# A change to a kernel

A Trainium2 kernel in raw Bass. Each change is traced through the code before it is run; then its result is given, and at the end why.

## The inputs

From the reference program:

~~~python
D_MODEL = 1024
BATCH = 1
SEQ = 256
DEPTH = 1
N_META = 16
N_HEADS = 16
N_KV_HEADS = 4
HEAD_DIM = 64
Q_PER_KV = N_HEADS // N_KV_HEADS
Q_DIM = N_HEADS * HEAD_DIM
KV_DIM = N_KV_HEADS * HEAD_DIM
WINDOW = 128
ATT_BLOCK = 128
N_BUCKETS = 32
MAX_DISTANCE = 128
SSM_EXPAND = 2
D_INNER = SSM_EXPAND * D_MODEL
SSM_HEAD_DIM = 64
N_SSM_HEADS = D_INNER // SSM_HEAD_DIM
N_GROUPS = 4
HEADS_PER_GROUP = N_SSM_HEADS // N_GROUPS
D_STATE = 128
CONV_WIDTH = 4
CONV_DIM = D_INNER + 2 * N_GROUPS * D_STATE
CHUNK = 128
DT_MIN = 0.001
DT_MAX = 0.1
N_EXPERTS = 32
TOP_K = 4
D_FF = D_MODEL
SWIGLU_ALPHA = 1.702
SWIGLU_LIMIT = 7.0
MOE_BLOCK = 256
N_BRANCHES = 2
EPS = 1e-5
IN_SIZES = (Q_DIM, KV_DIM, KV_DIM, D_INNER, CONV_DIM, N_SSM_HEADS, N_BRANCHES * D_MODEL)
IN_DIM = sum(IN_SIZES)
kernel_name = "hybrid_swa_ssd_moe_block"
_drawn_inputs = setup_inputs
def setup_inputs(seed: int = 0) -> dict:
    key = jax.random.key(seed)
    ks = jax.random.split(key, 24)
    def nrm(k, shape, scale):
        return jax.random.normal(k, shape, jnp.float32) * scale
    def gain(k, shape):
        return 1.0 + nrm(k, shape, 0.02)
    dt0 = jnp.exp(jax.random.uniform(ks[8], (DEPTH, N_SSM_HEADS), jnp.float32)
                  * (math.log(DT_MAX) - math.log(DT_MIN)) + math.log(DT_MIN))
    return {
        "x": nrm(ks[0], (BATCH, SEQ, D_MODEL), 1.0),
        "meta_tokens": nrm(ks[1], (N_META, D_MODEL), 1.0),
        "rel_bias": nrm(ks[2], (N_BUCKETS, N_HEADS), 0.5),
        "norm_mix_g": gain(ks[3], (DEPTH, D_MODEL)),
        "w_in": nrm(ks[4], (DEPTH, D_MODEL, IN_DIM), D_MODEL ** -0.5),
        "attn_sinks": nrm(ks[5], (DEPTH, N_HEADS), 0.5),
        "conv_w": nrm(ks[6], (DEPTH, CONV_WIDTH, CONV_DIM), CONV_WIDTH ** -0.5),
        "conv_b": nrm(ks[7], (DEPTH, CONV_DIM), 0.01),
        "dt_bias": dt0 + jnp.log(-jnp.expm1(-dt0)),
        "a_log": jnp.log(jax.random.uniform(ks[9], (DEPTH, N_SSM_HEADS), jnp.float32, 1.0, 16.0)),
        "d_skip": gain(ks[10], (DEPTH, N_SSM_HEADS)),
        "ssm_norm_g": gain(ks[11], (DEPTH, D_INNER)),
        "w_attn_br": nrm(ks[12], (DEPTH, Q_DIM, D_MODEL), Q_DIM ** -0.5),
        "w_ssm_br": nrm(ks[13], (DEPTH, D_INNER, D_MODEL), D_INNER ** -0.5),
        "w_out": nrm(ks[14], (DEPTH, D_MODEL, D_MODEL), D_MODEL ** -0.5),
        "norm_ffn_g": gain(ks[15], (DEPTH, D_MODEL)),
        "w_router": nrm(ks[16], (DEPTH, D_MODEL, N_EXPERTS), D_MODEL ** -0.5),
        "b_router": nrm(ks[17], (DEPTH, N_EXPERTS), 0.01),
        "w_exp_in": nrm(ks[18], (DEPTH, N_EXPERTS, D_MODEL, 2 * D_FF), D_MODEL ** -0.5),
        "b_exp_in": nrm(ks[19], (DEPTH, N_EXPERTS, 2 * D_FF), 0.01),
        "w_exp_out": nrm(ks[20], (DEPTH, N_EXPERTS, D_FF, D_MODEL), D_FF ** -0.5),
        "b_exp_out": nrm(ks[21], (DEPTH, N_EXPERTS, D_MODEL), 0.01),
        "norm_final_g": gain(ks[22], (D_MODEL,)),
    }
def setup_inputs(seed=0):
    import zlib
    import numpy as np
    out = dict(_drawn_inputs(seed))
    spreads = {}
    factors = {'attn_sinks': 8.0, 'b_exp_in': 8.0, 'b_exp_out': 8.0, 'norm_final_g': 2.83}
    for name, (base, spread) in spreads.items():
        noise = np.random.default_rng([zlib.crc32(name.encode()), seed]).standard_normal(out[name].shape)
        drawn = base * np.exp(spread * noise) if base else spread * noise
        out[name] = jnp.asarray(drawn.astype(out[name].dtype))
    for name, factor in factors.items():
        out[name] = (out[name] * factor).astype(out[name].dtype)
    return out
~~~

## The kernel

This version passes the check below. Parts that the changes do not touch are left out, as marked.

~~~python
import math
from contextlib import ExitStack
import numpy as np
import concourse.bass as bass
from concourse import mybir
F32 = mybir.dt.float32
BF16 = mybir.dt.bfloat16
U32 = mybir.dt.uint32
I32 = mybir.dt.int32
ALU = mybir.AluOpType
ACT = mybir.ActivationFunctionType
AX = mybir.AxisListType.X
P = 128
D = 1024
KT = D // P
META = 16
SEQ = 256
NT = META + SEQ
BLK = 128
HEADS, KV, HD = 16, 4, 64
NB, MAXD, WINDOW = 32, 128, 128
# ... lines 22 to 31 left out
EPS = 1e-5
ALPHA, LIMIT = 1.702, 7.0
COL_Q, COL_K, COL_V, COL_Z = 0, 1024, 1280, 1536
# ... lines 35 to 41 left out
FSLOTS = 7
# ... lines 43 to 45 left out
VL = 400
# ... lines 47 to 60 left out
class Chain:
    def __init__(self, eng, sem, base=0):
        self.eng, self.sem, self.base, self.n = eng, sem, base, 0
    def link(self, ins):
        self.n += 1
        ins.then_inc(self.sem, 1)
        self.eng.wait_ge(self.sem, self.base + self.n)
def hybrid_layer(nc, x, meta, rel, g_mix, w_in, sinks, conv_w, conv_b, dt_bias, a_log, d_skip, g_ssm,
                 w_att, w_ssm, w_out, g_ffn, w_rt, b_rt, w1, b1, w2, b2, g_fin, c_sq, c_oh, out):
    ctx = ExitStack()
    with ctx:
        def sb(name, shape, dt=F32):
            return ctx.enter_context(nc.sbuf_tensor(name, shape, dt))
        def sem(name):
            return ctx.enter_context(nc.semaphore(name))
        ring = sb("ring", [P, SLOTS, SLOT])
        squares = sb("squares", [P, 5, P])
        ident, tri_le, tri_gt, ones, iota2 = (squares[:, i, :] for i in range(5))
# ... lines 79 to 81 left out
        cols = sb("cols", [P, 152])
        col_cw, col_cb = cols[:, 0:96], cols[:, 96:120]
        col_gmix, col_gffn, col_gssm = cols[:, 120:128], cols[:, 128:136], cols[:, 136:152]
        dtb, alog, dskip, brt = (sb(n, [P, 32]) for n in ("dtb", "alog", "dskip", "brt"))
        sink_nat, sink_p = sb("sink_nat", [P, HEADS]), sb("sink_p", [P, HEADS])
        half_neg = sb("half_neg", [P, 8])
        ssq, rstd = sb("ssq", [P, 8]), sb("rstd", [P, 8])
        dts = sb("dts", [P, 7, 96])
# ... lines 90 to 92 left out
        tab = sb("tab", [NB + 1, 2, HEADS])
# ... lines 94 to 105 left out
        uT = at(0, KT, NT)
# ... lines 107 to 110 left out
        R = 11520
        qT = at(R, KT, SEQ)
        kT = at(R + 2048, KV // 2, NT)
        vTC = at(R + 3136, 3, KV * HD)
        toep = at(R + 3904, HEADS, LK)
        xin = at(R + 3904, 3, D)
        dtT = at(6400, NT)
        logit = at(R + 10560, 2, 2, LK)
        ohs = at(R + 10560, 2, VL)
        avec = at(R + 11360, 2, VL)
        pT = at(R + 12224, 2, 640)
# ... lines 122 to 146 left out
        upart = at(R + 10240, 3, 2, D, dt=BF16)
# ... lines 148 to 153 left out
        s2 = at(5760, SEQ)
        gwt = at(6016, 2, P)
        usel = at(R + 4096, KT, CAP)
# ... lines 157 to 162 stand in the diff
        wtok = at(SM + 176, 2, 40)
        ident3 = at(SM + 256, 40)
        ofl = at(SM + 296, 8)
# ... lines 166 to 175 left out
        gfin, fin = odd_bufs[0][:, 0:D], odd_bufs[0][:, D:3 * D].rearrange("p (c d) -> p c d", c=2)
        bank = [ctx.enter_context(nc.psum_tensor(f"bank{i}", [P, 512], F32)) for i in range(8)]
        bias_rows = nc.dram_tensor("bias_rows", (HEADS, 2, VL), F32, kind="Internal").ap()
        slot_loaded = [sem(f"slot_loaded{i}") for i in range(SLOTS)]
# ... lines 180 to 186 stand in the diff
        zeros_set, sq_done, ssq_ready, rstd_ready, un_ready, acc_final, tail_chain = (sem(n) for n in (
            "zeros_set", "sq_done", "ssq_ready", "rstd_ready", "un_ready", "acc_final", "tail_chain"))
        tile_ready, tile_saved = sem("tile_ready"), sem("tile_saved")
        rows_T, cols_saved, tab_ready, avec_ready, avec_saved = (sem(n) for n in (
            "rows_T", "cols_saved", "tab_ready", "avec_ready", "avec_saved"))
        a_ready, cum_ready, decay_ready, alog_exp, nabs_ready, dt_exp = (sem(n) for n in (
            "a_ready", "cum_ready", "decay_ready", "alog_exp", "nabs_ready", "dt_exp"))
        qk_ready, logit_done, max_ready, exp_ready, p_ready, pt_ready, ptm_saved, ptb_saved, pv_ready, ya_saved = (
            sem(n) for n in ("qk_ready", "logit_done", "max_ready", "exp_ready", "p_ready", "pt_ready",
                             "ptm_saved", "ptb_saved", "pv_ready", "ya_saved"))
        conv_ready, csig_ready, xs_ready, tr_ready, tr_saved, xdec0_ready, st0_ready, st0_saved, z_ready, z_saved = (
            sem(n) for n in ("conv_ready", "csig_ready", "xs_ready", "tr_ready", "tr_saved", "xdec0_ready",
                             "st0_ready", "st0_saved", "z_ready", "z_saved"))
        au_ready, seg_ready, e_ready, m_ready, y_ready, y_done, yn_ready = (sem(n) for n in (
            "au_ready", "seg_ready", "e_ready", "m_ready", "y_ready", "y_done", "yn_ready"))
        gate_ready, gate_saved, branch_used, gsig_ready, m_done, h_ready, h_done = (sem(n) for n in (
            "gate_ready", "gate_saved", "branch_used", "gsig_ready", "m_done", "h_ready", "h_done"))
        u2_ready, u2_saved, lg_ready, b2_cleared, topexp_in, topexp_ready, mask_ready, rank_ready, up_done, resid_done = (
            sem(n) for n in ("u2_ready", "u2_saved", "lg_ready", "b2_cleared", "topexp_in", "topexp_ready", "mask_ready", "rank_ready", "up_done", "resid_done",
                             ))
        b1_ready, flag_ready, hid_ready = sem("b1_ready"), sem("flag_ready"), sem("hid_ready")
        g_ready, gat_ready, s2_ready, s2_saved, usel_ready, glu_ready, esig_ready, hs_ready, hT_ready, hT_saved = (
            sem(n) for n in ("g_ready", "gat_ready", "s2_ready", "s2_saved", "usel_ready", "glu_ready",
                             "esig_ready", "hs_ready", "hT_ready", "hT_saved"))
        b_ready, gw_ready, ye_saved, last_sc_ready, fin_ready = (sem(n) for n in (
            "b_ready", "gw_ready", "ye_saved", "last_sc_ready", "fin_ready"))
        def cols_of(w, c0, kt=KT, k0=0, n=256):
            return w[k0 * P:(k0 + kt) * P, c0:c0 + n].rearrange("(k p) c -> p k c", p=P)
        def slot_view(s, *shape):
            names = "abc"[:len(shape)]
            return ring[:, s, 0:int(np.prod(shape))].rearrange(
                f"p ({' '.join(names)}) -> p {' '.join(names)}", **{names[i]: shape[i] for i in range(len(shape))})
        chunks = []
        def add(*parts):
# ... lines 221 to 238 stand in the diff
        cz = [[add((lambda s: slot_view(s, 4, 512), cols_of(w_in, COL_Z + 512 * n, kt=4, k0=4 * h, n=512)))
               for h in range(2)] for n in range(4)]
        w_att_v = w_att.rearrange("(j h r d) c -> h j d r c", j=2, h=2, r=4)
        def att_branch_chunk(dp):
            parts = []
            for half in range(2):
                for j in range(2):
                    parts.append((lambda s, half=half, j=j: slot_view(s, KT, 256)[64 * half:64 * half + 64, 4 * j:4 * j + 4, :],
                                  w_att_v[half, j, :, :, 256 * dp:256 * dp + 256]))
            return add(*parts)
        ca = [att_branch_chunk(dp) for dp in range(2)]
        cs = []
        for dp in range(4):
            if dp >= 2:
                ca.append(att_branch_chunk(dp))
            cs.append([add((K8, cols_of(w_ssm, 256 * dp, k0=k0))) for k0 in (0, 8)])
        co = [add((lambda s: slot_view(s, 2, 1024), cols_of(w_out, 0, kt=2, k0=2 * i, n=1024))) for i in range(4)]
        FRONT = len(chunks)
        loaded_at, seen = [], [0] * SLOTS
        for n, parts in enumerate(chunks):
            seen[n % FSLOTS] += 16 * len(parts)
# ... lines 260 to 269 stand in the diff
        def branch_chunk(j):
            dp, bi = branch_order[j]
            return (ca[dp], *cs[dp])[bi]
# ... lines 273 to 281 stand in the diff
            for n in pair:
                released[n] = (z_ready, 2 * i + 2)
        for dp in range(4):
            for n in cg[dp]:
                released[n] = (gate_ready, 2 * dp + 2)
            for bi, n in enumerate((ca[dp], *cs[dp])):
                released[n] = (branch_used, branch_order.index((dp, bi)) + 1)
        for n in co:
            released[n] = (h_ready, 2)
# ... lines 291 to 310 left out
            src += [w2_v[ahead:][one, h].rearrange("e p f -> p (e f)") for h in range(2)]
            return src
        G_PASS, EXP = E + 2, E + 1
# ... lines 314 to 322 stand in the diff
                    dst = dst.rearrange("p (c f) -> p c f", c=2)
                sp.dma_start(dst, src).then_inc(loaded, 16)
            sources = expert_sources(0), expert_sources(1)
            for n, parts in enumerate(chunks):
                if n == ca[0] + FSLOTS + 1:
                    sp.wait_ge(y_done, 8)
                    for i in range(2):
                        fetch(i, sources[0][i], 0)
                if n == co[0]:
                    sp.wait_ge(tile_ready, T_END)
                    fetch(2, sources[0][2], 0)
                if n >= FSLOTS:
                    sp.wait_ge(*released[n - FSLOTS])
                for dst, src in parts:
                    sp.dma_start(dst(n % FSLOTS), src).then_inc(slot_loaded[n % FSLOTS], 16)
            def first_experts():
                sp.wait_ge(branch_used, 12)
                fetch(3, sources[0][3], 0)
                fetch(4, sources[0][4], 0)
                sp.wait_ge(m_done, 8)
                fetch(5, sources[0][5], 0)
                sp.wait_ge(h_ready, 2)
                for i in range(3):
                    fetch(i, sources[1][i], 1)
                sp.wait_ge(lg_ready, 1)
                fetch(3, sources[1][3], 1)
            def doubled(sources, odd, used):
                for i in DOUBLED:
                    sp.wait_ge(slot_used, used + (i + 1))
                    fetch(i, sources[i], odd)
            def single(sources, odd, used):
                for i in range(DOUBLED.stop, PARTS):
                    sp.wait_ge(slot_used, used + (i + 1))
# ... lines 356 to 372 left out
            sp.wait_ge(flag_ready, 1)
            more = sp.value_load(ofl[0:1, 0:1].bitcast(I32), min_val=0, max_val=1)
            with sp.If(more):
# ... lines 376 to 383 left out
                sp.wait_ge(slot_used, PASSES * E * PARTS - PARTS + 1)
            sp.wait_ge(slot_used, E * PARTS - PARTS + 1)
            sp.dma_start(gfin, bass.AP(g_fin.tensor, 0, [[0, P], [1, D]])).then_inc(gfin_in, 16)
            for c in range(2):
                sp.wait_ge(fin_ready, c + 1)
                sp.dma_start(out[c * P:(c + 1) * P, :], fin[:, c, :]).then_inc(out_done, 16)
# ... lines 390 to 404 stand in the diff
            pool.dma_start(wdt[:, :, :], cols_of(w_in, COL_DT, n=SH)).then_inc(vec_in, 16)
            pool.dma_start(wrt[:, :, :].rearrange("p (s k) e -> p s k e", k=2), w_rt.rearrange("(s p k) e -> p s k e", p=P, k=2)).then_inc(vec_in, 16)
# ... lines 407 to 413 stand in the diff
                pool.dma_start(toep[:, :, 0:META], toeplitz(0, 0, META)).then_inc(toep_in, 16)
                pool.dma_start(toep[:, :, META:NT], toeplitz(META, 1, SEQ)).then_inc(toep_in, 16)
                pool.dma_start(toep[:, :, NT:NT + META], toeplitz(BLK, 0, META)).then_inc(toep_in, 16)
                pool.dma_start(toep[:, :, NT + META:LK], toeplitz(BLK + META, 1, BLK)).then_inc(toep_in, 16)
            for n in range(1, 7):
                rsqrt(n)
                if n == 2:
                    pool.wait_ge(y_done, 8)
                    pool.dma_start(xres, x.rearrange("(c p) d -> p c d", p=P)).then_inc(xres_in, 16)
                    pool.wait_ge(tile_ready, T_END)
# ... lines 424 to 431 left out
                    for half in range(2):
                        pool.dma_start(ysb[CAP * half:CAP * half + E, :], b2[:, 512 * half:512 * half + 512]).then_inc(b2_in, 16)
        @block.scalar
# ... lines 435 to 461 stand in the diff
            def tile(p):
                act.wait_ge(tile_ready, p + 1)
# ... lines 464 to 474 stand in the diff
                if i == 4:
                    saved(sc.activation(dtT[0:SH, :], tile(T_DT)[0:SH, 0:NT], ACT.Copy))
                saved(sc.activation(qT[:, i, ::-1], tile(T_Q[i])[:, 0:SEQ], ACT.Copy))
                if i == 4:
                    b = tile(T_DTT)
                    ch.link(sc.activation(dts[0:META, 2, 0:SH], b[0:META, 0:SH], ACT.Copy))
                    saved(sc.activation(dts[:, 2, SH:3 * SH], b[:, SH:3 * SH], ACT.Copy))
            act.wait_ge(vec_in, 7 * 16)
            sc.activation(dts[:, 6, 0:SH], alog[:, :], ACT.Exp).then_inc(alog_exp, 1)
            act.wait_ge(nabs_ready, 1)
            sc.activation(dts[:, 4, :], dts[:, 3, :], ACT.Exp).then_inc(dt_exp, 1)
# ... lines 486 to 504 left out
            def att_save_y(t):
                act.wait_ge(pv_ready, t + 1)
                sc.activation(yaT[:, t, :].rearrange("p (c q) -> p c q", c=2)[:, :, ::-1],
                              bank[7][:, 0:SEQ].rearrange("p (c q) -> p c q", c=2), ACT.Copy).then_inc(ya_saved, 1)
            def gate_save(d):
                act.wait_ge(gate_ready, d + 1)
                sc.activation(gsig[:, d, :], bank[2 + d % 2][:, :], ACT.Copy).then_inc(gate_saved, 1)
# ... lines 512 to 531 left out
            def conv_tr(i):
# ... lines 533 to 537 left out
                if i < 4:
                    ch.link(sc.activation(bTC[0:META, 0, i * P:(i + 1) * P], b[0:META, 0:P], ACT.Copy))
                    sc.activation(bTC[:, 1, i * P:(i + 1) * P], b[:, P:2 * P], ACT.Copy).then_inc(tr_saved, 1)
                else:
# ... lines 542 to 545 left out
                    sc.activation(xTC[:, :, j * P:(j + 1) * P],
                                  b[:, P:3 * P].rearrange("p (c n) -> p c n", c=2), ACT.Copy).then_inc(tr_saved, 1)
            def st0_save(g):
                act.wait_ge(st0_ready, g + 1)
                sc.activation(hst[:, g, :], bank[6][:, :], ACT.Copy).then_inc(st0_saved, 1)
            def z_evict(it):
# ... lines 552 to 556 left out
                sc.activation(ztmp[:, it % 2, :], z_bank(it)[:, :], ACT.Copy).then_inc(z_saved, 1)
# ... lines 558 to 590 left out
            for i in range(16):
                act.wait_ge(tile_ready, T_Y + i + 1)
                saved(sc.activation(yT[:, i, :], bank[4 + i % 4][:, 0:SEQ], ACT.Copy,
                                    scale=col_gssm[:, i:i + 1]))
# ... lines 595 to 613 left out
            def s2_save(n):
                act.wait_ge(s2_ready, n + 1)
                sc.activation(s2, bank[6][:, 0:SEQ], ACT.Copy).then_inc(s2_saved, 1)
            def expert(t):
                for half in range(2):
                    act.wait_ge(glu_ready, t * 2 + half + 1)
                    sc.activation(sig[:, half, :], glu[:, half, :], ACT.Sigmoid, scale=ALPHA).then_inc(esig_ready, 1)
                s2_save(t + 1)
                for half in range(2):
                    act.wait_ge(hT_ready, t * 2 + half + 1)
                    sc.activation(hT[:, half, :, :], bank[4 + half][:, 0:256].rearrange("p (b n) -> p b n", b=2),
                                  ACT.Copy).then_inc(hT_saved, 1)
                act.wait_ge(slot_used, t * PARTS + PARTS)
                sc.activation(ysb, bank[6][:, :], ACT.Copy).then_inc(ye_saved, 1)
            act.wait_ge(s2_ready, 1)
            sc.activation(s2[:, 0:P], bank[6][:, 0:P], ACT.Copy).then_inc(ye_saved, 1)
            sc.activation(s2[:, P:SEQ], bank[6][:, P:SEQ], ACT.Copy).then_inc(s2_saved, 1)
# ... lines 631 to 637 left out
            for i in range(4):
                act.wait_ge(last_sc_ready, i + 1)
                squared(sc.activation(glu.rearrange("p a b -> p (a b)"), bank[i][:, :], ACT.Square,
                                      accum_out=ssq[:, i:i + 1]), 13 + i + 1)
        @block.vector
        def _(dve):
            v = nc.vector
            ch = Chain(dve, dve_chain)
            def done(ins, s, val):
# ... lines 647 to 665 stand in the diff
            raw, nabs, ex, tt, acc1 = (dts[:, i, :] for i in (2, 3, 4, 5, 1))
            c3 = (lambda v_: v_.rearrange("p (c h) -> p c h", c=3))
            bc = (lambda v_: v_.unsqueeze(1).to_broadcast([P, 3, SH]))
            dve.wait_ge(tile_saved, T_DTT + 1)
            ch.link(v.tensor_tensor(c3(raw), c3(raw), bc(dtb[:, :]), ALU.add))
            ch.link(v.tensor_scalar(tt, raw, -1.0, None, ALU.mult))
            done(v.tensor_tensor(nabs, raw, tt, ALU.min), nabs_ready, 1)
            ch.link(v.tensor_scalar(raw, raw, 0.0, None, ALU.max))
            dve.wait_ge(dt_exp, 1)
            ch.link(v.tensor_scalar(tt, ex, 2.0, None, ALU.add))
# ... lines 676 to 735 left out
            def conv(i):
                ct = conv_tiles[i]
                w = (lambda k: col_cw[:, k * 24 + ct:k * 24 + ct + 1])
                dve.wait_ge(tile_saved, T_X + i + 1)
# ... lines 740 to 798 left out
            def group_scale(half):
                dve.wait_ge(sq_done, 3 + 4 * (half + 1))
                m = ssq[:, 4 * half:4 * half + 4]
                done(v.tensor_scalar(m, m, float(G) / DI, EPS, ALU.mult, ALU.add), ssq_ready, 2 + half)
            def group_norm(half):
                dve.wait_ge(rstd_ready, 2 + half)
# ... lines 805 to 844 left out
            for d in range(8):
# ... lines 846 to 854 left out
                done(v.tensor_tensor(mT[:, d, :], gmul[:, d % 2, 0:256], gmul[:, d % 2, 256:512], ALU.add), m_done, d + 1)
            dve.wait_ge(xres_in, 16)
            for c in range(2):
                dve.wait_ge(h_ready, c + 1)
                for n in range(2):
                    done(v.tensor_tensor(acc[:, c, 512 * n:512 * n + 512], bank[2 * c + n][:, :],
                                         xres[:, c, 512 * n:512 * n + 512], ALU.add), h_done, 2 * c + n + 1)
                dve.wait_ge(sq_done, 12 + c)
                done(v.tensor_scalar(ssq[:, c:c + 1], ssq[:, c:c + 1], 1.0 / D, EPS, ALU.mult, ALU.add), ssq_ready, 4 + c)
                dve.wait_ge(rstd_ready, 4 + c)
# ... lines 865 to 871 stand in the diff
                ch.link(v.tensor_copy(upart[:, 1, c, :], ures[:, c, :]))
                ch.link(v.tensor_tensor(ures[:, c, :], ures[:, c, :], upart[:, 1, c, :], ALU.subtract))
                done(v.tensor_copy(upart[:, 2, c, :], ures[:, c, :]), up_done, c + 1)
            ch.link(v.tensor_tensor(tri_lt_b, tri_le, ident, ALU.subtract))
# ... lines 876 to 879 left out
            for i in range(3):
                ch.link(v.tensor_copy(ident3[E * i:E * i + E, 0:E], ident[E * i:E * i + E, E * i:E * i + E]))
# ... lines 882 to 921 left out
            def usel_save(n):
                dve.wait_ge(gat_ready, n + 1)
                v.tensor_tensor(usel, bank[7][:, :].rearrange("p (k s) -> p k s", k=KT),
                                col_gffn.unsqueeze(2).to_broadcast([P, KT, CAP]), ALU.mult).then_inc(usel_ready, 1)
# ... lines 926 to 979 left out
            for c in range(2):
                dve.wait_ge(sq_done, 13 + 2 * c + 2)
                tail.link(v.tensor_tensor(ssq[:, 4 + c:5 + c], ssq[:, 2 * c:2 * c + 1], ssq[:, 2 * c + 1:2 * c + 2], ALU.add))
                done(v.tensor_scalar(ssq[:, 4 + c:5 + c], ssq[:, 4 + c:5 + c], 1.0 / D, EPS, ALU.mult, ALU.add), ssq_ready, 6 + c)
                dve.wait_ge(rstd_ready, 6 + c)
                for n in range(2):
                    ins = v.scalar_tensor_tensor(fin[:, c, 512 * n:512 * n + 512], bank[2 * c + n][:, :], rstd[:, 4 + c:5 + c],
                                                 gfin[:, 512 * n:512 * n + 512], ALU.mult, ALU.mult)
                ins.then_inc(fin_ready, 1)
        @block.tensor
        def _(pe):
# ... lines 991 to 997 stand in the diff
            for k in range(2):
                ins = tn.transpose(bank[4][:, 160 + 4 * k:164 + 4 * k], gffn4[0:4, k::2], ident[0:4, 0:4])
            ins.then_inc(rows_T, 1)
            pe.wait_ge(tab_ready, 1)
            mm(bank[5][0:HEADS, 0:VL], tab[0:NB + 1, 1, :], ohs[0:NB + 1, 0, :], True, True)
            mm(bank[6][0:HEADS, 0:VL], tab[0:NB + 1, 1, :], ohs[0:NB + 1, 1, :], True, True).then_inc(avec_ready, 1)
            def tile(p):
                if p >= 4:
                    pe.wait_ge(tile_saved, p - 3)
                return bank[p % 4]
# ... lines 1008 to 1035 stand in the diff
                    b = tile(T_DT)
                    pe.wait_ge(vec_in, 7 * 16)
# ... lines 1038 to 1047 stand in the diff
                    for c, (t0, t1) in enumerate(spans):
                        ins = tn.transpose(b[0:t1 - t0, SH * c:SH * c + SH], dtT[0:SH, t0:t1], ident[0:SH, 0:SH])
                    ready(ins)
            pe.wait_ge(avec_saved, 1)
            pe.wait_ge(tile_saved, T_X)
            def att_qk(t):
                if t >= 1:
                    pe.wait_ge(logit_done, 2 * t)
                for queries, k1, c0 in ((slice(0, BLK), NT, 0), (slice(BLK, SEQ), META + BLK, NT)):
# ... lines 1057 to 1085 left out
            def gate_half(h):
# ... lines 1087 to 1090 left out
                arrived(pe, n)
                wg = slot_view(n % FSLOTS, KT, 256)
                for k in range(KT):
                    ins = mm(bank[2 + d % 2][:, 256 * gi:256 * gi + 256], wg[:, k, P * (d % 2):P * (d % 2) + P],
                             uT[:, k, META:NT], k == 0, k == KT - 1)
                if gi:
                    ins.then_inc(gate_ready, 1)
            att_qk(0)
# ... lines 1099 to 1104 stand in the diff
            ins.then_inc(cum_ready, 1)
            pe.wait_ge(decay_ready, 1)
            for _ in range(GATE_FIRST - 4):
# ... lines 1108 to 1131 left out
            def state0(g):
# ... lines 1133 to 1135 left out
                mm(bank[6][:, :], bTC[:, 0, P * g:P * g + P], xdec0, True, True).then_inc(st0_ready, 1)
            def z_tile(it):
                g, c = divmod(it, 2)
                t0 = META + BLK * c
# ... lines 1140 to 1148 left out
            def ssd_seg(it):
                g, c = divmod(it, 2)
                t0 = META + BLK * c
# ... lines 1152 to 1155 left out
                mm(cb_bank(it)[:, 0:BLK], bT[:, g, t0:t0 + BLK], cT[:, g, t0:t0 + BLK], True, True)
                for j in range(2):
                    ins = mm(bank[j][:, :], tri_gt, au[:, it % 2, 4 * j:4 * j + 4, :], True, True)
                ins.then_inc(seg_ready, 1)
            for i in range(24 + 5):
# ... lines 1161 to 1167 stand in the diff
                if i == 2:
                    pe.wait_ge(ya_saved, 8)
                    pe.wait_ge(zeros_set, 2)
                if 0 <= i - 2 < 24:
                    conv_transposes(i - 2)
                if i == 25:
                    pe.wait_ge(tile_saved, T_Y)
# ... lines 1175 to 1177 left out
            def ssd_y(it):
                g, c = divmod(it, 2)
                t0 = META + BLK * c
# ... lines 1181 to 1199 left out
            def branch(j, halves=(0, 1)):
# ... lines 1201 to 1203 left out
                c0 = 0 if bi == 0 else 256
# ... lines 1205 to 1216 left out
            for i in range(16):
                pe.wait_ge(yn_ready, 4 if i < 8 else 8)
                if i >= 4:
                    pe.wait_ge(tile_saved, T_Y + i - 3)
                b = bank[4 + i % 4]
                for c in range(2):
                    ins = tn.transpose(b[:, P * c:P * c + P], zy[:, c, P * i:P * i + P], ident)
                ready(ins)
                if i in (3, 7):
                    branch(1, (i // 4,))
            for j in range(2, 12):
                if branch_order[j][1]:
# ... lines 1229 to 1235 stand in the diff
                        ins.then_inc(u2_ready, 1)
            def router(c):
                for k in range(KT):
                    if k % 4 == 0:
                        pe.wait_ge(u2_saved, 2 * c + k // 4 + 1)
                    ins = mm(bank[4][:, E * c:E * c + E], u2T[:, k, P * c:P * c + P], wrt[:, k, :], k == 0, k == KT - 1)
# ... lines 1242 to 1272 left out
            mm(bank[5][:, 2 * E:3 * E], ones_b, maskb[:, 1, :], False, True).then_inc(rank_ready, 1)
# ... lines 1274 to 1353 left out
            for c in range(2):
                for half in range(2):
                    r = slice(CAP * half, CAP * half + CAP)
                    mm(bank[2 * c + half][:, :], s2[r, P * c:P * c + P], ysb[r, :], False, True).then_inc(last_sc_ready, 1)
def kernel(**inputs):
# ... lines 1359 to 1371 left out
    squares = np.stack([i[:, None] == i[None, :], i[:, None] <= i[None, :], i[:, None] > i[None, :],
# ... lines 1373 to 1385 left out
~~~

## The check

Each version is built for the chip and then run in the instruction-level simulator with its race detector on. The run must end, and the outputs must be finite and agree with the reference within bounds. A version can fail by a data race, a semaphore race, a deadlock, NaN or inf, wrong values, a read of memory that it has not written, or a refusal by the build. The simulator fills memory that was never written with NaN and refuses most reads of bytes that still belong to an earlier tile.

## Change 1, to the kernel above

~~~diff
--- before.py
+++ after.py
@@ -157,6 +157,7 @@
         hT = at(R + 4608, 2, 2, P)
         lin = hsw = at(R + 5120, 2, 256)
         SM = R + 13312
+        xT_bank = [0, 1, 2, 3, 7, 4, 2, 3]
         gsel = at(SM, 2, CAP, dt=BF16)
         bsel = at(SM + 64, CAP, dt=BF16)
         pos = at(SM + 96, 2, 40)
@@ -180,7 +181,10 @@
         slot_used = sem("slot_used")
         even_loaded = [sem(f"even_loaded{i}") for i in range(PARTS)]
         odd_loaded = [sem(f"odd_loaded{i}") for i in DOUBLED]
-        x_in, const_in, vec_in, row_in, rel_in = (sem(n) for n in ("x_in", "const_in", "vec_in", "row_in", "rel_in"))
+        const_in, vec_in, row_in, rel_in = (sem(n) for n in ("const_in", "vec_in", "row_in", "rel_in"))
+        x_in, ident_in = [sem(f"x_in{c}") for c in range(3)], sem("ident_in")
+        xT_ready, uT_even, uT_odd, pads_set, last_ssq, last_rstd, meta_ready = (sem(n) for n in (
+            "xT_ready", "uT_even", "uT_odd", "pads_set", "last_ssq", "last_rstd", "meta_ready"))
         toep_out, toep_in, xres_in, b1_in, b1_spread, b2_in, gfin_in, out_done = (sem(n) for n in (
             "toep_out", "toep_in", "xres_in", "b1_in", "b1_spread", "b2_in", "gfin_in", "out_done"))
         dve_chain, act_chain = sem("dve_chain"), sem("act_chain")
@@ -221,18 +225,9 @@
             chunks.append(parts)
             return len(chunks) - 1
         K8 = (lambda s: slot_view(s, KT, 256))
-        ck = add((K8, cols_of(w_in, COL_K)))
-        cvv = add((K8, cols_of(w_in, COL_V)))
-        cq = []
-        for j in range(2):
-            for r in range(0, 4, 2):
-                parts = []
-                for half in range(2):
-                    c0 = COL_Q + (8 * j + 4 * half + r) * HD
-                    for i in range(2):
-                        parts.append((lambda s, half=half, i=i: slot_view(s, KT, 2, 128)[:, :, i, HD * half:HD * half + HD],
-                                      cols_of(w_in, c0 + HD * i, n=HD)))
-                cq.append(add(*parts))
+        K4 = (lambda s: slot_view(s, 4, 512))
+        ckv = [add((K4, cols_of(w_in, COL_K, kt=4, k0=4 * h, n=512))) for h in range(2)]
+        cq = [[add((K4, cols_of(w_in, COL_Q + 512 * j, kt=4, k0=4 * h, n=512))) for h in range(2)] for j in range(2)]
         cg = [[add((K8, cols_of(w_in, COL_G + D * gi + 256 * dp))) for gi in range(2)] for dp in range(4)]
         conv_tiles = [16 + i for i in range(8)] + list(range(16))
         cx = [add((K8, cols_of(w_in, COL_X + conv_tiles[2 * i] * P))) for i in range(12)]
@@ -260,10 +255,10 @@
             loaded_at.append(seen[n % FSLOTS])
         def arrived(eng, n):
             eng.wait_ge(slot_loaded[n % FSLOTS], loaded_at[n])
-        T_U, T_K, T_V = 0, 8, 10
-        T_DT, T_DTT = 17, 19
-        T_Q = [13, 14, 15, 16, 18, 20, 21, 22]
-        T_X = 23
+        T_K, T_V = 0, 2
+        T_DT, T_DTT = 9, 11
+        T_Q = [5, 6, 7, 8, 10, 12, 13, 14]
+        T_X = 15
         T_Y = T_X + 24
         T_END = T_Y + 16
         branch_order = [(0, 0), (1, 0), (0, 1), (0, 2), (1, 1), (1, 2)] + [(dp, bi) for dp in (2, 3) for bi in range(3)]
@@ -273,9 +268,10 @@
         def branch_done(dp):
             return branch_order.index((dp, 2)) + 1
         released = [None] * FRONT
-        released[ck], released[cvv] = (tile_ready, T_K + 2), (tile_ready, T_V + 3)
-        for i, n in enumerate(cq):
-            released[n] = (tile_ready, T_Q[2 * i + 1] + 1)
+        for h in range(2):
+            released[ckv[h]] = (tile_ready, T_V + 3)
+            for j in range(2):
+                released[cq[j][h]] = (tile_ready, T_Q[4 * j + 3] + 1)
         for i, n in enumerate(cx):
             released[n] = (tile_ready, T_X + 2 * i + 2)
         for i, pair in enumerate(cz):
@@ -314,9 +310,11 @@
         block = ctx.enter_context(nc.Block())
         @block.sync
         def _(sp):
-            sp.dma_start(xin[:, 1:3, :], x.rearrange("(c p) d -> p c d", p=P)).then_inc(x_in, 16)
-            sp.dma_start(xin[0:META, 0, :], meta).then_inc(x_in, 16)
-            sp.wait_ge(row_in, 5 * 16)
+            sp.dma_start(xin[0:META, 0, :], meta).then_inc(x_in[0], 16)
+            for c in range(2):
+                sp.dma_start(xin[:, c + 1, :], x[c * P:(c + 1) * P, :]).then_inc(x_in[c + 1], 16)
+            sp.dma_start(tab[0:NB, 0, :], rel).then_inc(rel_in, 16)
+            sp.dma_start(ohs[0:NB + 1, :, :], c_oh).then_inc(rel_in, 16)
             def fetch(i, src, odd):
                 dst, loaded = expert_buf(i, odd)
                 if i >= 4:
@@ -390,15 +388,15 @@
             sp.wait_ge(out_done, 32)
         @block.gpsimd
         def _(pool):
-            pool.dma_start(ohs[0:NB + 1, :, :], c_oh).then_inc(rel_in, 16)
-            pool.dma_start(tab[0:NB, 0, :], rel).then_inc(rel_in, 16)
-            norms = ((0, 3), (0, 4), (4, 8), (0, 1), (1, 2), (4, 5), (5, 6))
+            norms = ((0, 2), (0, 4), (4, 8), (0, 1), (1, 2), (4, 5), (5, 6))
             def rsqrt(n):
                 pool.wait_ge(ssq_ready, n + 1)
                 a, b = norms[n]
                 pool.tensor_tensor(rstd[:, a:b], ssq[:, a:b], half_neg[:, a:b],
                                    ALU.pow).then_inc(rstd_ready, 1)
             rsqrt(0)
+            pool.wait_ge(last_ssq, 1)
+            pool.tensor_tensor(rstd[:, 2:3], ssq[:, 2:3], half_neg[:, 2:3], ALU.pow).then_inc(last_rstd, 1)
             for dst, src, n in ((dtb, dt_bias, SH), (alog, a_log, SH), (dskip, d_skip, SH), (brt, b_rt, E),
                                 (sink_nat, sinks, HEADS)):
                 pool.dma_start(dst[:, :], bass.AP(src.tensor, 0, [[0, P], [1, n]])).then_inc(vec_in, 16)
@@ -407,7 +405,7 @@
             pool.wait_ge(avec_saved, 1)
             pool.dma_start(bias_rows, avec[0:HEADS, :, :]).then_inc(toep_out, 16)
             pool.wait_ge(toep_out, 16)
-            pool.wait_ge(tile_ready, T_U + 8)
+            pool.wait_ge(xT_ready, 8)
             def toeplitz(x0, half, n):
                 return bass.AP(bias_rows.tensor, half * VL + x0, [[1, P], [2 * VL, HEADS], [1, n]])
             with nc.allow_non_contiguous_dma(reason="short runs of the bias"):
@@ -435,27 +433,33 @@
         def _(act):
             sc = nc.scalar
             ch = Chain(act, act_chain)
-            act.dma_start(squares[:, :, :], c_sq).then_inc(const_in, 16)
+            act.dma_start(ident, c_sq[:, 0, :]).then_inc(ident_in, 16)
             act.dma_start(rows[0:96, 0, :], conv_w.rearrange("w (i c) -> (w i) c", c=P)).then_inc(row_in, 16)
             act.dma_start(rows[96:120, 0, :], conv_b.rearrange("(i c) -> i c", c=P)).then_inc(row_in, 16)
             act.dma_start(rows[0:8, 1, :], g_mix.rearrange("(i c) -> i c", c=P)).then_inc(row_in, 16)
             act.dma_start(gffn4[0:4, :], g_ffn.rearrange("(s c) -> s c", s=4)).then_inc(row_in, 16)
             act.dma_start(rows[8:24, 1, :], g_ssm.rearrange("(i c) -> i c", c=P)).then_inc(row_in, 16)
+            act.dma_start(squares[:, 1:5, :], c_sq[:, 1:5, :]).then_inc(const_in, 16)
             def squared(ins, val):
                 ins.then_inc(sq_done, 1)
                 act.wait_ge(sq_done, val)
-            act.wait_ge(x_in, 32)
             act.wait_ge(zeros_set, 1)
             for c, r in ((0, META), (1, P), (2, P)):
+                act.wait_ge(x_in[c], 16)
                 squared(sc.activation(uT.rearrange("p k n -> p (k n)")[0:r, 0:D], xin[0:r, c, :], ACT.Square,
                                       accum_out=ssq[0:r, c:c + 1]), c + 1)
+            act.wait_ge(rstd_ready, 1)
+            sc.activation(xin[0:META, 0, :], xin[0:META, 0, :], ACT.Copy, scale=rstd[0:META, 0:1]).then_inc(meta_ready, 1)
             act.wait_ge(rows_T, 1)
+            ch.link(sc.activation(cols[:, 120:128], bank[4][:, 128:136], ACT.Copy))
             ch.link(sc.activation(cols[:, 0:120], bank[4][:, 0:120], ACT.Copy))
-            ch.link(sc.activation(cols[:, 120:128], bank[4][:, 128:136], ACT.Copy))
             ch.link(sc.activation(cols[:, 136:152], bank[4][:, 136:152], ACT.Copy))
             sc.activation(col_gffn.rearrange("p (s k) -> p k s", k=2), bank[4][:, 160:168].rearrange("p (k s) -> p k s", k=2),
                           ACT.Copy).then_inc(cols_saved, 1)
             act.wait_ge(cols_saved, 1)
+            for k in range(0, KT, 2):
+                act.wait_ge(xT_ready, k + 1)
+                sc.activation(uT[:, k, :], bank[xT_bank[k]][:, 0:NT], ACT.Copy, scale=col_gmix[:, k:k + 1]).then_inc(uT_even, 1)
             act.wait_ge(avec_ready, 1)
             ch.link(sc.activation(avec[0:HEADS, 0, :], bank[5][0:HEADS, 0:VL], ACT.Copy))
             sc.activation(avec[0:HEADS, 1, :], bank[6][0:HEADS, 0:VL], ACT.Copy).then_inc(avec_saved, 1)
@@ -464,11 +468,10 @@
                 return bank[p % 4]
             def saved(ins):
                 ins.then_inc(tile_saved, 1)
-            for k in range(KT):
-                saved(sc.activation(uT[:, k, :], tile(T_U + k)[:, 0:NT], ACT.Copy, scale=col_gmix[:, k:k + 1]))
             for j in range(2):
                 b = tile(T_K + j)
                 saved(sc.activation(kT[:, j, :], b[:, 0:NT], ACT.Copy))
+            act.wait_ge(pads_set, 1)
             for c, r in ((0, META), (1, P), (2, P)):
                 saved(sc.activation(vTC[0:r, c, :], tile(T_V + c)[0:r, 0:256], ACT.Copy))
             for i in range(8):
@@ -647,19 +650,28 @@
                 ins.then_inc(s, 1)
                 dve.wait_ge(s, val)
             ch.link(v.memset(half_neg[:, :], -0.5))
-            ch.link(v.memset(ssq[:, :], 1.0))
-            ch.link(v.memset(dts[:, :, :], 0.0))
+            done(v.memset(ssq[:, :], 1.0), zeros_set, 1)
             ch.link(v.memset(tab[NB:NB + 1, :, :], 1.0))
-            ch.link(v.memset(vTC[:, :, :], 0.0))
-            done(v.memset(pT[:, :, :], 0.0), zeros_set, 1)
             dve.wait_ge(rel_in, 32)
             done(v.tensor_copy(tab[0:NB + 1, 1, :].rearrange("p (j r h) -> p j r h", j=2, r=4),
                                tab[0:NB + 1, 0, :].rearrange("p (j h r) -> p j r h", j=2, h=2)), tab_ready, 1)
+            dve.wait_ge(sq_done, 2)
+            done(v.tensor_scalar(ssq[:, 0:2], ssq[:, 0:2], 1.0 / D, EPS, ALU.mult, ALU.add), ssq_ready, 1)
             dve.wait_ge(sq_done, 3)
-            done(v.tensor_scalar(ssq[:, 0:3], ssq[:, 0:3], 1.0 / D, EPS, ALU.mult, ALU.add), ssq_ready, 1)
-            dve.wait_ge(rstd_ready, 1)
-            for c, r in ((0, META), (1, P), (2, P)):
-                done(v.tensor_scalar(xin[0:r, c, :], xin[0:r, c, :], rstd[0:r, c:c + 1], None, ALU.mult), un_ready, c + 1)
+            done(v.tensor_scalar(ssq[:, 2:3], ssq[:, 2:3], 1.0 / D, EPS, ALU.mult, ALU.add), last_ssq, 1)
+            for c in range(1, 3):
+                if c == 1:
+                    dve.wait_ge(rstd_ready, 1)
+                else:
+                    dve.wait_ge(last_rstd, 1)
+                done(v.tensor_scalar(xin[:, c, :], xin[:, c, :], rstd[:, c:c + 1], None, ALU.mult), un_ready, c)
+            dve.wait_ge(cols_saved, 1)
+            for k in range(1, KT, 2):
+                dve.wait_ge(xT_ready, k + 1)
+                done(v.tensor_scalar(uT[:, k, :], bank[xT_bank[k]][:, 0:NT], col_gmix[:, k:k + 1], None, ALU.mult), uT_odd, k // 2 + 1)
+            ch.link(v.memset(vTC[:, :, :], 0.0))
+            ch.link(v.memset(dts[:, :, :], 0.0))
+            done(v.memset(pT[:, :, :], 0.0), pads_set, 1)
             dve.wait_ge(vec_in, 7 * 16)
             ch.link(v.tensor_copy(sink_p[:, :].rearrange("p (j r h) -> p j r h", j=2, r=4),
                                   sink_nat[:, :].rearrange("p (j h r) -> p j r h", j=2, h=2)))
@@ -865,7 +877,7 @@
                 dve.wait_ge(b1_spread, 32)
                 done(v.tensor_scalar(un[:, c, :].rearrange("p (s k q) -> p s q k", s=4, k=2),
                                      acc[:, c, :].rearrange("p (s q k) -> p s q k", s=4, k=2),
-                                     rstd[:, c:c + 1], None, ALU.mult), un_ready, 4 + c)
+                                     rstd[:, c:c + 1], None, ALU.mult), un_ready, 3 + c)
                 ch.link(v.tensor_copy(upart[:, 0, c, :], un[:, c, :]))
                 dve.wait_ge(resid_done, c + 1)
                 ch.link(v.tensor_tensor(ures[:, c, :], un[:, c, :], upart[:, 0, c, :], ALU.subtract))
@@ -991,7 +1003,7 @@
             tn = nc.tensor
             def mm(o, lhsT, rhs, first, last):
                 return tn.matmul(o, lhsT, rhs, start=first, stop=last, skip_group_check=True)
-            pe.wait_ge(const_in, 16)
+            pe.wait_ge(ident_in, 16)
             pe.wait_ge(row_in, 5 * 16)
             tn.transpose(bank[4][:, 0:120], rows[0:120, 0, :], ident[0:120, 0:120])
             tn.transpose(bank[4][:, 128:152], rows[0:24, 1, :], ident[0:24, 0:24])
@@ -1008,28 +1020,36 @@
             def ready(ins):
                 ins.then_inc(tile_ready, 1)
             spans = ((0, META), (META, META + BLK), (META + BLK, NT))
-            pe.wait_ge(un_ready, 3)
+            pe.wait_ge(un_ready, 2)
+            pe.wait_ge(meta_ready, 1)
             for k in range(KT):
-                b = tile(T_U + k)
+                if k == 5:
+                    pe.wait_ge(cols_saved, 1)
+                if k == 6:
+                    pe.wait_ge(uT_even, 2)
+                if k == 7:
+                    pe.wait_ge(uT_odd, 2)
                 for c, (t0, t1) in enumerate(spans):
-                    ins = tn.transpose(b[:, t0:t1], xin[0:t1 - t0, c, k * P:(k + 1) * P], ident[0:t1 - t0, 0:t1 - t0])
-                ready(ins)
-            def project(p, n, w, cols_n):
+                    ins = tn.transpose(bank[xT_bank[k]][:, t0:t1], xin[0:t1 - t0, c, k * P:(k + 1) * P], ident[0:t1 - t0, 0:t1 - t0])
+                ins.then_inc(xT_ready, 1)
+            def project(p, ns, w, cols_n):
                 b = tile(p)
-                arrived(pe, n)
                 for k in range(KT):
+                    if k % (KT // len(ns)) == 0:
+                        arrived(pe, ns[k * len(ns) // KT])
+                    if p == T_K and k % 2 == 0:
+                        pe.wait_ge(uT_even, k // 2 + 1)
+                    if p == T_K and k % 2 == 1:
+                        pe.wait_ge(uT_odd, k // 2 + 1)
                     ins = mm(b[:, 0:cols_n], w(k), uT[:, k, NT - cols_n:NT], k == 0, k == KT - 1)
                 ready(ins)
-            pe.wait_ge(tile_saved, T_U + 8)
+            wkv = [slot_view(ckv[h] % FSLOTS, 4, 512) for h in range(2)]
             for j in range(2):
-                wk = slot_view(ck % FSLOTS, KT, 256)
-                project(T_K + j, ck, lambda k, j=j, wk=wk: wk[:, k, P * j:P * j + P], NT)
-            wv = slot_view(cvv % FSLOTS, KT, 256)
+                project(T_K + j, ckv, lambda k, j=j: wkv[k // 4][:, k % 4, P * j:P * j + P], NT)
             for c, (t0, t1) in enumerate(spans):
                 b = tile(T_V + c)
-                arrived(pe, cvv)
                 for k in range(KT):
-                    ins = mm(b[0:t1 - t0, 0:256], uT[:, k, t0:t1], wv[:, k, :], k == 0, k == KT - 1)
+                    ins = mm(b[0:t1 - t0, 0:256], uT[:, k, t0:t1], wkv[k // 4][:, k % 4, 256:512], k == 0, k == KT - 1)
                 ready(ins)
             for i in range(8):
                 if i == 4:
@@ -1038,10 +1058,14 @@
                     for k in range(KT):
                         ins = mm(b[0:SH, 0:NT], wdt[:, k, :], uT[:, k, :], k == 0, k == KT - 1)
                     ready(ins)
-                n = cq[i // 2]
-                wq = slot_view(n % FSLOTS, KT, 2, 128)
-                r = i % 2
-                project(T_Q[i], n, lambda k, wq=wq, r=r: wq[:, k, r, :], SEQ)
+                wq = [slot_view(cq[i // 4][h] % FSLOTS, 4, 512).rearrange("p k (f r d) -> p k f r d", f=2, r=4) for h in range(2)]
+                b = tile(T_Q[i])
+                for k in range(KT):
+                    if k % 4 == 0:
+                        arrived(pe, cq[i // 4][k // 4])
+                    for f in range(2):
+                        ins = mm(b[HD * f:HD * f + HD, 0:SEQ], wq[k // 4][:, k % 4, f, i % 4, :], uT[:, k, META:NT], k == 0, k == KT - 1)
+                ready(ins)
                 if i == 4:
                     b = tile(T_DTT)
                     pe.wait_ge(tile_saved, T_DT + 1)
@@ -1099,6 +1123,7 @@
             half_units = iter(range(16))
             for _ in range(4):
                 gate_half(next(half_units))
+            pe.wait_ge(const_in, 16)
             pe.wait_ge(a_ready, 1)
             for i, m in enumerate((tri_le, tri_gt, ones)):
                 ins = mm(bank[7][:, 96 * i:96 * i + 96], m, aa, True, True)
@@ -1161,7 +1186,7 @@
                 if i < 24:
                     n = cx[i // 2]
                     wx = slot_view(n % FSLOTS, KT, 256)
-                    project(T_X + i, n, lambda k, wx=wx, i=i: wx[:, k, P * (i % 2):P * (i % 2) + P], NT)
+                    project(T_X + i, (n,), lambda k, wx=wx, i=i: wx[:, k, P * (i % 2):P * (i % 2) + P], NT)
                 if i == 24:
                     pe.wait_ge(tile_saved, T_X + 21)
                     z_tile(0)
@@ -1229,7 +1254,7 @@
                     pe.wait_ge(tile_saved, T_Y + 8 * branch_order[j][1])
                 branch(j)
             def ffn_transposes(c):
-                pe.wait_ge(un_ready, 4 + c)
+                pe.wait_ge(un_ready, 3 + c)
                 for k in range(KT):
                     ins = tn.transpose(bank[4 + 2 * c + k // 4][:, P * (k % 4):P * (k % 4) + P], un[:, c, P * k:P * k + P], ident)
                     if k % 4 == 3:
~~~

### Trace

1. The diff, in order.
- `xT_bank = [0,1,2,3,7,4,2,3]` is new.
- `x_in` becomes three semaphores. `ident_in`, `xT_ready`, `uT_even`, `uT_odd`, `pads_set`, `last_ssq`, `last_rstd` and `meta_ready` are new.
- Chunks `ck`, `cvv` and four `cq` become `ckv[2]` and `cq[2][2]`.
- The tile numbers drop by 8, and `released` is redone.
- SP loads `xin` in three DMAs plus `tab` and `ohs`, and no longer waits for `row_in`.
- Pool splits the first rsqrt and waits on `xT_ready`.
- ACT loads `ident` first and `squares[:,1:5]` last, scales the meta rows, and writes the even uT tiles.
- DVE moves the memsets to `pads_set`, scales x and writes the odd uT tiles. `un_ready` targets become 3+c.
- PE changes its transposes, `project` and the Q projection, and gets a `const_in` wait.

2. Start-up on DVE, ACT and Pool. `half_neg` is linked, then `ssq` raises `zeros_set` to 1. ACT waits on it before writing `accum_out=ssq[0:r,c]`. DVE waits `sq_done` 2 and rewrites `ssq[:,0:2]` while ACT may be writing `ssq[:,2:3]`; these bytes are disjoint. Column 0 rows 16 to 127 hold 1.0 from the memset, so pow sees finite values. Pool writes `rstd[:,0:2]`, then `rstd[:,2:3]` after `last_ssq`. DVE c=1 waits `rstd_ready` 1 and c=2 waits `last_rstd` 1. Each reader has its own producer.

3. Is scaling xin in place ordered after its squares? Chunk 0 is scaled by ACT, which waited on its own `sq_done`. Chunk 1 goes through `sq_done` 2, `ssq_ready`, `rstd_ready`. Chunk 2 goes through `sq_done` 3, `last_ssq`, `last_rstd`. PE waits `un_ready` 2 and `meta_ready` 1 before any transpose of xin. The count is 1 for c=1 and 2 for c=2, then 3+c gives 3 and 4 on both DVE and PE. It agrees.

4. The squares also leave junk in uT elements 0:1024, which is k=0 to 3. DVE writes uT k=1 and 3 only after `sq_done` 3, and ACT writes k=0 and 2 after its own wait. No unordered overwrite.

5. PSUM banks for the transposes. k=0 to 3 take banks 0 to 3, untouched so far. k=4 takes bank 7, also untouched. k=5 takes bank 4, where the gain rows stood; PE waits `cols_saved` 1, which follows the linked copies out of bank 4. k=6 takes bank 2 and waits `uT_even` 2, given by ACT for k=2. k=7 takes bank 3 and waits `uT_odd` 2, given by DVE for k=3. ACT reads banks 0,2,7,2 and DVE reads 1,3,4,3, so the two never share a bank. The avec matmuls use 5 and 6, and ACT drains them later.

6. `tile(p)` does not wait for p under 4. Could K tile 0 hit bank 0 while ACT reads it? `project` with p==T_K waits `uT_even` 1 before the k=0 matmul, which is the release of bank 0. Through k=7 it waits `uT_even` 4 and `uT_odd` 4, so banks 1, 2, 3, 4 and 7 are also free for everything PE issues next, and all of uT is written before the V tiles.

7. Deadlock around start. DVE needs `rel_in` 32, now from two SP DMAs with no wait before them. PE needs `tab_ready`, then `un_ready` and `meta_ready`. ACT gives `meta_ready` before waiting `rows_T`, and `rows_T` needs only `ident_in` and `row_in`. ACT then gives `cols_saved`, needed by DVE's odd loop and by PE at k=5. ACT's k=0 and 2 need `xT_ready` 1 and 3, before PE's k=6 wait. DVE's k=1 and 3 need 2 and 4, before k=7. ACT reaches `avec_ready` later, and Pool waits `avec_saved` after its vector loads. No cycle.

8. `tab` and its ones row. The DMA writes `tab[0:NB,0,:]` and the memset writes row NB; they are disjoint, and the memset is linked before the copy. The copy waits for both DMAs.

9. Late memsets. `vTC`, `dts` and `pT` are cleared before `pads_set` 1. ACT waits on it after the K tiles and before the first `vTC` write; its writes to `dts` come later. `tile_saved` carries the order to PE, and DVE's own uses follow its wait. The bytes of `vTC` (R+3136 to R+3904) and `pT` (R+12224 to R+13504) touch neither `xin` (from R+3904 to R+6976) nor `avec` (ends R+12160). `zeros_set` 2 comes from a line left out, and its first increment remains.

10. `toep` (from R+3904) overlays xin. Pool waits `xT_ready` 8, after every PE read of xin, and PE had waited for the scalers. Ordered.

11. Tile numbering. K 0,1; V 2,3,4; Q 5 to 8; DT 9; Q 10; DTT 11; Q 12 to 14; X from 15. PE and ACT both follow this order, i=4 wrapping DT, Q, DTT. The shift is 8, so `p % 4` keeps every later bank. For tile 4, `tile_saved` 1 releases bank 0, and so on.

12. Chunks. Six before and six after, so later slot numbers stay. `ckv` are 0,1 and `cq` 2,3 and 4,5. `released[ckv]` is `tile_ready` 5, after V tile 2. `cq[0]` is 9, after tile 8; `cq[1]` is 15, after tile 14. All six sit in the first 7 slots, so no release is needed to load them. `project` with two chunks calls `arrived` at k=0 for ns[0] and k=4 for ns[1], with one at k=0.

13. Weight columns. K spans 1024 to 1279 and V 1280 to 1535, so 512 columns from COL_K give K at `P*j` and V at 256:512. Old Q tile 4j+r held head 8j+4·half+r at partitions 64·half. The new view `(f r d)` with f=2, r=4 selects head 8j+4f+r and writes it at 64f. For i=5: j=1, r=1, heads 9 and 13, as before.

14. The Q matmuls interleave two accumulation groups in one bank, both starting at k=0. Does the second start erase the first? The Trainium skill's PSUM page says the cleared region is the bank times the quadrants written, and groups in different quadrants are independent. f=0 writes partitions 0-63 and f=1 writes 64-127. Both use all 128 rows, so they differ only in column tile, which may share a bank. A 64-wide output starting at 64 is a legal column position.

15. The constants. `tri_le`, `tri_gt` and `ones` now arrive on `const_in`. PE waits for it before its cumulative matmuls; the earlier transposes need only `ident`. DVE's printed `tri_lt_b` comes after `h_ready`, behind that PE wait. DVE lines before `cum_ready` are partly left out and not judged.

16. SP's dropped `row_in` wait. Did it guard aliased bytes? It ordered only the arrival of the rows, not PE's read of them, so it could not have protected an overlay with the ring. The new DVE operands (one PSUM input, a [P,1] SBUF scalar, fp32 SBUF output) and ACT's [16,1] scale are legal.

17. Weighing. No fault follows from the printed lines. The riskiest access is the unguarded reuse of banks 0 to 3 by tiles 0 to 3, closed by the `uT_even` and `uT_odd` waits inside `project`; next come the interleaved Q groups, closed by their disjoint quadrants. What remains is an unseen reader of a moved constant or pad. The forecast is a pass.

Verdict before the run: it passes the check (chance of passing: 88 in 100).

### Result

The version passed the check. It also gave the right result on a Trainium2 chip.

## Why change 1 passed

A near version deadlocked:

~~~text
DeadlockException: Deadlock detected!
simulate(): machine quiescent with 50 timeline(s) still parked — deadlock:
  core 0 I-1207: parked on SemWait { wait: SyncWait { sync_type: semaphore, id: 202, ant_name: Some("u2_ready"), wait_mode: sem_ge_imm, wait_value: Some(1), wait_reg: None }, receive_overhead_ns: 8 }
  core 0 I-173: parked on SemWait { wait: SyncWait { sync_type: semaphore, id: 200, ant_name: Some("h_ready"), wait_mode: sem_ge_imm, wait_value: Some(2), wait_reg: None }, receive_overhead_ns: 0 }
[cut]
~~~

From that version to this one:

~~~diff
--- before.py
+++ after.py
@@ -878,5 +878,5 @@
                 done(v.tensor_scalar(un[:, c, :].rearrange("p (s k q) -> p s q k", s=4, k=2),
                                      acc[:, c, :].rearrange("p (s q k) -> p s q k", s=4, k=2),
-                                     rstd[:, c:c + 1], None, ALU.mult), un_ready, 4 + c)
+                                     rstd[:, c:c + 1], None, ALU.mult), un_ready, 3 + c)
                 ch.link(v.tensor_copy(upart[:, 0, c, :], un[:, c, :]))
                 dve.wait_ge(resid_done, c + 1)
@@ -1255,5 +1255,5 @@
                 branch(j)
             def ffn_transposes(c):
-                pe.wait_ge(un_ready, 4 + c)
+                pe.wait_ge(un_ready, 3 + c)
                 for k in range(KT):
                     ins = tn.transpose(bank[4 + 2 * c + k // 4][:, P * (k % 4):P * (k % 4) + P], un[:, c, P * k:P * k + P], ident)
~~~

The change moves the scaling of the 16 meta rows to ACT, signalled by `meta_ready`. DVE's loop `for c in range(1, 3)` therefore raises `un_ready` twice instead of three times. Every later absolute target on that semaphore must fall by one. The DVE line after the residual now ends `un_ready, 3 + c`, and `ffn_transposes` waits `3 + c`. These are 3 and 4, exactly the third and fourth increments.

The near version kept `4 + c` in both places. For c=0 the normalising instruction brings the count to 3. `done` then makes DVE wait for 4, and PE waits for 4 as well, while the fourth increment lies behind DVE's own wait. PE never runs the transposes that raise `u2_ready`, which fits I-1207 parked on `u2_ready` at 1. The wait of I-173 for `h_ready` 2 is likely a consequence of the same stall; the order of PE's calls there is left out and the printed message names no `un_ready` wait. The rule comes from the code: `wait_ge` takes an absolute count.

The other exposed place is the reuse of PSUM banks without `tile_saved`. The `uT_even` and `uT_odd` waits in `project`, and the waits at k=5, 6 and 7, cover it.

The trace in hindsight. The forecast was right. Step 3 decided it: it counted `un_ready` as 1 and 2 from the two x chunks, then 3 and 4 on both DVE and PE, the count that the near version got wrong. Steps 9 and 15 rested partly on left-out lines, for the second `zeros_set` increment and for early DVE readers of the moved constants; the passing run, under the race detector, settles both for the simulator. The interleaved Q groups of step 14 rest on the Trainium skill's PSUM page, and the separate correct run on the chip agrees with it.

To carry over. When a producer loop loses an iteration because another engine takes over part of its work, recount every later absolute wait on its semaphore, including the producer's own wait after its increment.
